# Split-weight and key/value stores moved to the ScalarE DMA queue, next-block norm statistics issued later, and reuse waits of the attention/FFN pools set per tile

A Trainium2 kernel in Tile, reviewed for correctness before it was run.

## The reference

~~~python
import math
import jax, jax.numpy as jnp
from jax import lax
import numpy as np
D_MODEL = 1024
BATCH = 1
SEQ = 2048
DEPTH = 1
CHUNK = 64
N_MEM = 256
MIX_WIDTH = D_MODEL
M_WIDTH = MIX_WIDTH // 2
M_HEADS = 4
M_HDIM = M_WIDTH // M_HEADS
M_CONV = 4
F_BIAS_LO = 3.0
F_BIAS_HI = 6.0
R_WIDTH = MIX_WIDTH - M_WIDTH
R_HDIM = 64
R_HEADS = R_WIDTH // R_HDIM
R_DECAY_LORA = 64
R_AAA_LORA = 64
R_GATE_LORA = 160
DECAY_SCALE = math.exp(-0.5)
X_HEADS = 4
X_HDIM = D_MODEL // X_HEADS
D_FF = 2816
FFN_CONV = 3
NORM_EPS = 1e-6
GN_EPS = 64e-5
M_COLS = 4 * M_WIDTH + 2 * M_HEADS
R_COLS = 3 * R_WIDTH + R_DECAY_LORA + R_AAA_LORA + R_GATE_LORA
IN_COLS = M_COLS + R_COLS
kernel_name = 'hybrid_mlstm_rwkv7_encoder'
def rmsnorm(x, g, eps=NORM_EPS):
    xf = x.astype(jnp.float32)
    y = xf * lax.rsqrt(jnp.mean(xf * xf, -1, keepdims=True) + eps)
    return (y * g.astype(jnp.float32)).astype(x.dtype)
def standardize_heads(y, eps):
    yf = y.astype(jnp.float32)
    mu = jnp.mean(yf, -1, keepdims=True)
    var = jnp.mean(jnp.square(yf - mu), -1, keepdims=True)
    return (yf - mu) * lax.rsqrt(var + eps)
def causal_dwconv(x, w, b):
    width = w.shape[0]
    seq = x.shape[1]
    xp = jnp.pad(x, ((0, 0), (width - 1, 0), (0, 0)))
    y = b
    for j in range(width):
        y = y + xp[:, j:j + seq] * w[j]
    return y
def token_shift(p, mu):
    prev = jnp.pad(p, ((0, 0), (1, 0), (0, 0)))[:, :-1]
    return p + (prev - p) * mu
def mlstm_chunkwise(q, k, v, i_pre, f_pre):
    B, H, S, dh = q.shape
    nc = S // CHUNK
    f32 = jnp.float32
    q = q.astype(f32).reshape(B, H, nc, CHUNK, dh) * (dh ** -0.5)
    k = k.astype(f32).reshape(B, H, nc, CHUNK, dh)
    v = v.astype(f32).reshape(B, H, nc, CHUNK, dh)
    logi = i_pre.astype(f32).reshape(B, H, nc, CHUNK)
    logf = jax.nn.log_sigmoid(f_pre.astype(f32)).reshape(B, H, nc, CHUNK)
    b = jnp.cumsum(logf, -1)
    g = b[..., -1]
    a = g[..., None] - b + logi
    m_loc = jnp.max(a, -1)
    wa = jnp.exp(a - m_loc[..., None])
    c_loc = jnp.einsum('bhclv,bhclk->bhcvk', v * wa[..., None], k)
    n_loc = jnp.einsum('bhcl,bhclk->bhck', wa, k)
    def step(carry, inp):
        c, n, m = carry
        g_c, m_l, c_l, n_l = inp
        m_new = jnp.maximum(g_c + m, m_l)
        s_old = jnp.exp(g_c + m - m_new)
        s_loc = jnp.exp(m_l - m_new)
        c_new = s_old[..., None, None] * c + s_loc[..., None, None] * c_l
        n_new = s_old[..., None] * n + s_loc[..., None] * n_l
        return (c_new, n_new, m_new), (c, n, m)
    init = (jnp.zeros((B, H, dh, dh), f32), jnp.zeros((B, H, dh), f32), jnp.zeros((B, H), f32))
    xs = (jnp.moveaxis(g, 2, 0), jnp.moveaxis(m_loc, 2, 0),
          jnp.moveaxis(c_loc, 2, 0), jnp.moveaxis(n_loc, 2, 0))
    _, (c_prev, n_prev, m_prev) = lax.scan(step, init, xs)
    c_prev = jnp.moveaxis(c_prev, 0, 2)
    n_prev = jnp.moveaxis(n_prev, 0, 2)
    m_prev = jnp.moveaxis(m_prev, 0, 2)
    inter = b + m_prev[..., None]
    causal = jnp.tril(jnp.ones((CHUNK, CHUNK), dtype=bool))
    d = jnp.where(causal, b[..., :, None] - b[..., None, :] + logi[..., None, :], -jnp.inf)
    m_t = jnp.maximum(inter, jnp.max(d, -1))
    s_int = jnp.exp(inter - m_t)
    p = jnp.exp(d - m_t[..., None]) * jnp.einsum('bhctd,bhcsd->bhcts', q, k)
    num = (s_int[..., None] * jnp.einsum('bhcvk,bhctk->bhctv', c_prev, q)
           + jnp.einsum('bhcts,bhcsv->bhctv', p, v))
    den = s_int * jnp.einsum('bhck,bhctk->bhct', n_prev, q) + jnp.sum(p, -1)
    h = num / jnp.maximum(jnp.abs(den), jnp.exp(-m_t))[..., None]
    return h.reshape(B, H, S, dh)
def rwkv7_scan(r, w, k, v, kk, a):
    B, S, H, N = r.shape
    def step(state, inp):
        r_t, w_t, k_t, v_t, kk_t, a_t = inp
        sk = jnp.einsum('bhvk,bhk->bhv', state, kk_t)
        state = (state * w_t[:, :, None, :]
                 - sk[..., None] * (kk_t * a_t)[:, :, None, :]
                 + v_t[..., None] * k_t[:, :, None, :])
        y = jnp.einsum('bhvk,bhk->bhv', state, r_t)
        return state, y
    xs = (jnp.moveaxis(r, 1, 0), jnp.moveaxis(w, 1, 0), jnp.moveaxis(k, 1, 0),
          jnp.moveaxis(v, 1, 0), jnp.moveaxis(kk, 1, 0), jnp.moveaxis(a, 1, 0))
    _, y = lax.scan(step, jnp.zeros((B, H, N, N), jnp.float32), xs)
    return jnp.moveaxis(y, 0, 1)
def hybrid_token_mixer(h, w_in, m_conv_w, m_conv_b, m_gate_b, m_norm_g, r_mu, r_w0, r_w_up,
                       r_a0, r_a_up, r_g_up, r_kk, r_ka, r_rk, r_gn_g, r_gn_b, w_out):
    B, S, _ = h.shape
    f32 = jnp.float32
    p = h @ w_in
    pm, pr = p[..., :M_COLS], p[..., M_COLS:]
    qk = jax.nn.silu(causal_dwconv(pm[..., :2 * M_WIDTH], m_conv_w, m_conv_b))
    q, k = qk[..., :M_WIDTH], qk[..., M_WIDTH:]
    v = pm[..., 2 * M_WIDTH:3 * M_WIDTH]
    o = pm[..., 3 * M_WIDTH:4 * M_WIDTH]
    gates = pm[..., 4 * M_WIDTH:] + m_gate_b
    i_pre, f_pre = gates[..., :M_HEADS], gates[..., M_HEADS:]
    def to_heads(t):
        return t.reshape(B, S, M_HEADS, M_HDIM).transpose(0, 2, 1, 3)
    hm = mlstm_chunkwise(to_heads(q), to_heads(k), to_heads(v),
                         i_pre.transpose(0, 2, 1), f_pre.transpose(0, 2, 1))
    hm = standardize_heads(hm.transpose(0, 2, 1, 3), NORM_EPS).reshape(B, S, M_WIDTH)
    y_m = (jax.nn.sigmoid(o.astype(f32)) * hm * m_norm_g.astype(f32)).astype(h.dtype)
    pr = token_shift(pr, r_mu)
    rr = pr[..., :R_WIDTH]
    kr = pr[..., R_WIDTH:2 * R_WIDTH]
    vr = pr[..., 2 * R_WIDTH:3 * R_WIDTH]
    off = 3 * R_WIDTH
    wd = pr[..., off:off + R_DECAY_LORA]
    off = off + R_DECAY_LORA
    ad = pr[..., off:off + R_AAA_LORA]
    off = off + R_AAA_LORA
    gd = pr[..., off:off + R_GATE_LORA]
    w = jnp.exp(-DECAY_SCALE * jax.nn.sigmoid((r_w0 + jnp.tanh(wd) @ r_w_up).astype(f32)))
    a = jax.nn.sigmoid((r_a0 + ad @ r_a_up).astype(f32))
    g = jax.nn.sigmoid(gd) @ r_g_up
    def rh(t):
        return t.astype(f32).reshape(B, S, R_HEADS, R_HDIM)
    kk = rh(kr * r_kk)
    kk = kk / jnp.maximum(jnp.sqrt(jnp.sum(kk * kk, -1, keepdims=True)), 1e-12)
    kr = kr.astype(f32) * (1.0 + (a - 1.0) * r_ka.astype(f32))
    rr, kr, vr, w, a = rh(rr), rh(kr), rh(vr), rh(w), rh(a)
    yr = rwkv7_scan(rr, w, kr, vr, kk, a)
    yr = (standardize_heads(yr, GN_EPS) * r_gn_g.astype(f32).reshape(R_HEADS, R_HDIM)
          + r_gn_b.astype(f32).reshape(R_HEADS, R_HDIM))
    yr = yr + jnp.sum(rr * kr * r_rk.astype(f32), -1, keepdims=True) * vr
    y_r = (yr.reshape(B, S, R_WIDTH) * g.astype(f32)).astype(h.dtype)
    return jnp.concatenate([y_m, y_r], -1) @ w_out
def mem_cross_attn(h, memn, w_q, w_kv, w_o):
    B, S, _ = h.shape
    M = memn.shape[1]
    q = (h @ w_q).reshape(B, S, X_HEADS, X_HDIM)
    kv = memn @ w_kv
    k = kv[..., :D_MODEL].reshape(B, M, X_HEADS, X_HDIM)
    v = kv[..., D_MODEL:].reshape(B, M, X_HEADS, X_HDIM)
    s = jnp.einsum('bshd,bmhd->bhsm', q, k).astype(jnp.float32) * (X_HDIM ** -0.5)
    pr = jax.nn.softmax(s, -1).astype(v.dtype)
    o = jnp.einsum('bhsm,bmhd->bshd', pr, v).reshape(B, S, D_MODEL)
    return o @ w_o
def conv_glu_ffn(h, w_up, conv_w, conv_b, w_down):
    u = h @ w_up
    gate, val = u[..., :D_FF], u[..., D_FF:]
    gate = causal_dwconv(gate, conv_w, conv_b)
    return (jax.nn.silu(gate) * val) @ w_down
def setup_inputs(seed: int = 0) -> dict:
    key = jax.random.key(seed)
    ks = iter(jax.random.split(key, 48))
    L = DEPTH
    def nrm(shape, scale):
        return jax.random.normal(next(ks), shape, jnp.float32) * scale
    def gain(shape):
        return 1.0 + nrm(shape, 0.02)
    def unif(shape, lo, hi):
        return jax.random.uniform(next(ks), shape, jnp.float32, minval=lo, maxval=hi)
    x = nrm((BATCH, SEQ, D_MODEL), 1.0)
    mem = nrm((BATCH, N_MEM, D_MODEL), 1.0)
    f_bias = jnp.linspace(F_BIAS_LO, F_BIAS_HI, M_HEADS, dtype=jnp.float32)
    m_gate_b = jnp.concatenate([nrm((L, M_HEADS), 0.1), f_bias + nrm((L, M_HEADS), 0.1)], -1)
    return {
        'x': x,
        'mem': mem,
        'norm_mix': gain((L, D_MODEL)),
        'w_in': nrm((L, D_MODEL, IN_COLS), D_MODEL ** -0.5),
        'm_conv_w': nrm((L, M_CONV, 2 * M_WIDTH), M_CONV ** -0.5),
        'm_conv_b': nrm((L, 2 * M_WIDTH), 0.02),
        'm_gate_b': m_gate_b,
        'm_norm_g': gain((L, M_WIDTH)),
        'r_mu': unif((L, R_COLS), 0.0, 1.0),
        'r_w0': unif((L, R_WIDTH), -2.0, 2.0),
        'r_w_up': nrm((L, R_DECAY_LORA, R_WIDTH), R_DECAY_LORA ** -0.5),
        'r_a0': nrm((L, R_WIDTH), 0.1),
        'r_a_up': nrm((L, R_AAA_LORA, R_WIDTH), R_AAA_LORA ** -0.5),
        'r_g_up': nrm((L, R_GATE_LORA, R_WIDTH), R_GATE_LORA ** -0.5),
        'r_kk': 0.85 + nrm((L, R_WIDTH), 0.05),
        'r_ka': 1.0 + nrm((L, R_WIDTH), 0.05),
        'r_rk': nrm((L, R_HEADS, R_HDIM), 0.1),
        'r_gn_g': gain((L, R_WIDTH)),
        'r_gn_b': nrm((L, R_WIDTH), 0.02),
        'w_out': nrm((L, MIX_WIDTH, D_MODEL), MIX_WIDTH ** -0.5),
        'norm_x': gain((L, D_MODEL)),
        'norm_mem': gain((L, D_MODEL)),
        'x_wq': nrm((L, D_MODEL, D_MODEL), D_MODEL ** -0.5),
        'x_wkv': nrm((L, D_MODEL, 2 * D_MODEL), D_MODEL ** -0.5),
        'x_wo': nrm((L, D_MODEL, D_MODEL), D_MODEL ** -0.5),
        'norm_ffn': gain((L, D_MODEL)),
        'f_up': nrm((L, D_MODEL, 2 * D_FF), D_MODEL ** -0.5),
        'f_conv_w': nrm((L, FFN_CONV, D_FF), FFN_CONV ** -0.5),
        'f_conv_b': nrm((L, D_FF), 0.02),
        'f_down': nrm((L, D_FF, D_MODEL), D_FF ** -0.5),
        'norm_final': gain((D_MODEL,)),
    }
def reference(x, mem, norm_mix, w_in, m_conv_w, m_conv_b, m_gate_b, m_norm_g, r_mu, r_w0,
              r_w_up, r_a0, r_a_up, r_g_up, r_kk, r_ka, r_rk, r_gn_g, r_gn_b, w_out,
              norm_x, norm_mem, x_wq, x_wkv, x_wo, norm_ffn, f_up, f_conv_w, f_conv_b,
              f_down, norm_final):
    for l in range(DEPTH):
        h = rmsnorm(x, norm_mix[l])
        x = x + hybrid_token_mixer(h, w_in[l], m_conv_w[l], m_conv_b[l], m_gate_b[l],
                                   m_norm_g[l], r_mu[l], r_w0[l], r_w_up[l], r_a0[l],
                                   r_a_up[l], r_g_up[l], r_kk[l], r_ka[l], r_rk[l],
                                   r_gn_g[l], r_gn_b[l], w_out[l])
        h = rmsnorm(x, norm_x[l])
        memn = rmsnorm(mem, norm_mem[l])
        x = x + mem_cross_attn(h, memn, x_wq[l], x_wkv[l], x_wo[l])
        h = rmsnorm(x, norm_ffn[l])
        x = x + conv_glu_ffn(h, f_up[l], f_conv_w[l], f_conv_b[l], f_down[l])
    return rmsnorm(x, norm_final)
_drawn_inputs = setup_inputs
def setup_inputs(seed=0):
    import zlib
    import numpy as np
    out = dict(_drawn_inputs(seed))
    spreads = {}
    factors = {'norm_mix': 2.95,
     'm_conv_b': 8.0,
     'm_norm_g': 7.728,
     'r_a0': 3.478,
     'r_kk': 8.0,
     'r_gn_g': 8.0,
     'r_gn_b': 7.778,
     'norm_x': 8.0,
     'norm_mem': 8.0,
     'norm_ffn': 4.121,
     'f_conv_b': 6.184,
     'norm_final': 2.902}
    for name, (base, spread) in spreads.items():
        noise = np.random.default_rng([zlib.crc32(name.encode()), seed]).standard_normal(out[name].shape)
        drawn = base * np.exp(spread * noise) if base else spread * noise
        out[name] = __import__('jax').numpy.asarray(drawn.astype(out[name].dtype))
    for name, factor in factors.items():
        out[name] = (out[name] * factor).astype(out[name].dtype)
    return out
~~~

## The kernel before

This version passed the check below.

Parts that the change does not touch are left out, as marked.

~~~python
import math
from contextlib import ExitStack
import numpy as np
import concourse.bacc as bacc
import concourse.bass as bass
import concourse.tile as tile
from concourse import mybir
from concourse._compat import with_exitstack
from concourse.bass_utils import run_bass_kernel_spmd
from concourse.masks import make_identity
F32 = mybir.dt.float32
FR = mybir.dt.float32r
AF = mybir.ActivationFunctionType
ALU = mybir.AluOpType
AX = mybir.AxisListType
PSUM = bass.MemoryType.PSUM
DRAM = bass.MemoryType.DRAM
P = 128
DM = 1024
KT = 8
DFF = 2816
NFF = DFF // P
NMEM = 256
XH = 4
DECAY = math.exp(-0.5)
TB = 512
C = 64
NC_ = TB // C
CM = 128
NEG = -1.0e30
VCOLS = {}
# ... lines 32 to 38 left out
    ):
        VCOLS[name] = (at, n)
        at += n
    return at
NV = _vec_layout()
NWIN = 31
@with_exitstack
def tile_hybrid_encoder(ctx: ExitStack, tc: tile.TileContext, t_in: dict, out: bass.AP, stage: str = "all"):
    nc = tc.nc
    S = t_in["xT"].shape[1]
    HALF = min(1024, S)
    NB = HALF // TB
    const = ctx.enter_context(tc.tile_pool(name="const", bufs=1))
    wpool = ctx.enter_context(tc.tile_pool(name="wpool", bufs=2))
    dram = ctx.enter_context(tc.tile_pool(name="dram", bufs=1, space=DRAM))
    ident = const.tile([P, P], F32, name="ident")
    make_identity(nc, ident)
    vec = const.tile([P, NV], F32, name="vec")
    nc.sync.dma_start(vec, t_in["vec"])
    ones = const.tile([P, 1], F32, name="ones")
    nc.vector.memset(ones, 1.0)
    nhalf = const.tile([P, 8], F32, name="nhalf")
    nc.vector.memset(nhalf, -0.5)
    def align(pool, nbytes):
        t_ = pool.tile([P, nbytes // 4], F32, name="align")
        nc.vector.memset(t_[:, 0:1], 0.0)
    align(const, 480)
    def V(name, j=0):
        at, n = VCOLS[name]
        assert j < n
        return vec[:, at + j:at + j + 1]
    RQ = nc.sync
    WQ = nc.sync
    y_dram = dram.tile([KT, P, S], F32, name="y_dram")
    WB = 4
    def load_raw(src):
        raw = wpool.tile([P, 8, P], F32, tag="wraw", name="wraw", bufs=2)
        WQ.dma_start(raw, src)
        return raw
    def split_w(raw, shape, pool, tags, bufs):
        hi = pool.tile(shape, FR, tag=tags[0], name="whi", bufs=bufs)
        nc.scalar.copy(hi, raw)
        lo = pool.tile(shape, FR, tag=tags[1], name="wlo", bufs=bufs)
        wn[0] += 1
        dve = wn[0] % wld[0] == 0 if wld[0] else False
        (nc.vector if dve else nc.gpsimd).tensor_tensor(lo, raw, hi.bitcast(F32), ALU.subtract)
        return hi, lo
    wld = [12]
    wn = [0]
    def halves():
        return [wpool.tile([P, 2, 4, P], FR, tag="whl", name="whl", bufs=WB) for _ in range(2)]
    def load_w(src, keep=None):
        raw = load_raw(src)
        w = halves()
        for q, t_ in enumerate(w):
            r_ = raw[:, 4 * q:4 * q + 4, :]
            nc.scalar.copy(t_[:, 0], r_)
            wn[0] += 1
            dve = wn[0] % wld[0] == 0 if wld[0] else False
            (nc.vector if dve else nc.gpsimd).tensor_tensor(t_[:, 1], r_, t_[:, 0].bitcast(F32), ALU.subtract)
            if keep is not None:
                WQ.dma_start(keep[q], t_.bitcast(F32))
        return [(t_[:, 0], t_[:, 1]) for t_ in w]
    w_split = dram.tile([NWIN, 2, P, 2, 4, P], F32, name="w_split")
    def load_in(n, blk):
        if blk == 0:
            return load_w(t_in["w_in"][n], w_split[n])
        w = halves()
        for q, t_ in enumerate(w):
            WQ.dma_start(t_.bitcast(F32), w_split[n, q])
        return [(t_[:, 0], t_[:, 1]) for t_ in w]
    pe = [0.0]
    DG = 1
    CF = 0.396
    def mm(out_, lhsT, rhs, **kw):
        m, n_ = int(np.prod(lhsT.shape[1:])), int(np.prod(rhs.shape[1:]))
        pe[0] += n_ / 2.4 if lhsT.dtype == FR else max(m, n_) * CF
        nc.tensor.matmul(out_, lhsT, rhs, **kw)
    def tr(out_, in_, idn):
        pe[0] += 0.83 * 128
        nc.tensor.transpose(out_, in_, idn)
    def dense_g(ps, w, acts, late=False):
        last = len(acts) - 1
        for k, a in enumerate(acts):
            hi, lo = w[k // 4]
            mm(ps, hi[:, k % 4, :], a[:, 0, :], start=(k == 0), stop=False)
            if not late:
                mm(ps, hi[:, k % 4, :], a[:, 1, :], start=False, stop=False)
            mm(ps, lo[:, k % 4, :], a[:, 0, :], start=False, stop=(k == last and not late))
            if k % DG == DG - 1:
                yield 0
        if late:
            for k, a in enumerate(acts):
                mm(ps, w[k // 4][0][:, k % 4, :], a[:, 1, :], start=False, stop=(k == last))
                if k % 3 == 2:
                    yield 0
    def dense(ps, w, acts, n=TB, late=False):
        last = len(acts) - 1
        for k, a in enumerate(acts):
            hi, lo = w[k // 4]
            nc.tensor.matmul(ps, hi[:, k % 4, :], a[:, 0, :n], start=(k == 0), stop=False)
            if not late:
                nc.tensor.matmul(ps, hi[:, k % 4, :], a[:, 1, :n], start=False, stop=False)
            nc.tensor.matmul(ps, lo[:, k % 4, :], a[:, 0, :n], start=False, stop=(k == last and not late))
        if late:
            for k, a in enumerate(acts):
                nc.tensor.matmul(ps, w[k // 4][0][:, k % 4, :], a[:, 1, :n], start=False, stop=(k == last))
    def rsqrt_small(out_, in_, scale, eps, n):
# ... lines 147 to 154 left out
    qk_dram = dram.tile([2, KT, P, 2, 2, NMEM], F32, name="qk_dram")
    vo_dram = dram.tile([KT, 2, P, 2, 4, P], F32, name="vo_dram")
    def kv_prep(kt, sm, T, PQ, PD):
        wld[0] = 2
        ssq = sm.tile([P, 2, 2], F32, name="mssq")
        for j in range(2):
            for hf in range(2):
                xt = T(name="mtok")
                nc.sync.dma_start(xt, t_in["mem"][j * P:(j + 1) * P, hf * TB:(hf + 1) * TB])
                nc.scalar.activation(xt, xt, AF.Square, accum_out=ssq[:, j, hf:hf + 1])
        rs = sm.tile([P, 2], F32, name="mrs")
# ... lines 166 to 171 left out
        for k in range(KT):
            xr = T((P, NMEM), name="mraw")
            nc.sync.dma_start(xr, t_in["memT"][k * P:(k + 1) * P, :])
            nc.vector.scalar_tensor_tensor(xr, xr, V("norm_mem", k), bc, ALU.mult, ALU.mult)
            if k % 2 == 0:
                m2 = kt.tile([P, 2, 2, NMEM], FR, tag="kt", name="mem")
            m_ = m2[:, k % 2]
            split_sbuf(m_[:, 0, :], m_[:, 1, :], xr)
            ms.append(m_)
        def proj_t(src, h):
            t_ = kt.tile([P, 2, 2, NMEM], FR, tag="kt", name="kvT")
            for dt in range(2):
                w = load_w(t_in[src][2 * h + dt])
                ps = PD((P, NMEM), "kps")
                dense(ps, w, ms, NMEM)
                split_psum(t_[:, dt, 0, :], t_[:, dt, 1, :], ps)
            return t_
        def evac(ps):
            hi = T((P, TB), "phi", FR)
            lo = T((P, TB), "plo", FR)
            split_psum(hi, lo, ps)
            return hi.bitcast(F32), lo.bitcast(F32)
        for h in range(XH):
            kT = proj_t("w_k", h)
            wq = [load_w(t_in["w_qT"][2 * h + dt]) for dt in range(2)]
            for kp in range(KT // 2):
                ps = PD((P, 2, NMEM), "qkps")
                for u in range(2):
                    k = 2 * kp + u
                    for dt in range(2):
                        hi, lo = wq[dt][k // 4]
                        c = k % 4
                        nc.tensor.matmul(ps[:, u, :], hi[:, c, :], kT[:, dt, 0, :], start=(dt == 0), stop=False)
                        nc.tensor.matmul(ps[:, u, :], hi[:, c, :], kT[:, dt, 1, :], start=False, stop=False)
                        nc.tensor.matmul(ps[:, u, :], lo[:, c, :], kT[:, dt, 0, :], start=False, stop=(dt == 1))
                for i, t_ in enumerate(evac(ps.rearrange("p u n -> p (u n)"))):
                    nc.sync.dma_start(qk_dram[h // 2, 2 * kp:2 * kp + 2, :, i, h % 2, :].rearrange("k p n -> p k n"),
                                      t_.rearrange("p (k n) -> p k n", k=2))
            vT = proj_t("w_v", h)
            for oc in range(2):
                w = load_w(t_in["w_ov"][2 * h + oc])
                for mt in range(2):
                    ps = PD(name="vops")
                    ms_ = slice(mt * P, (mt + 1) * P)
                    for dt in range(2):
                        hi, lo = (t_.rearrange("p c n -> p (c n)") for t_ in w[dt])
                        nc.tensor.matmul(ps, vT[:, dt, 0, ms_], hi, start=(dt == 0), stop=False)
                        nc.tensor.matmul(ps, vT[:, dt, 0, ms_], lo, start=False, stop=False)
                        nc.tensor.matmul(ps, vT[:, dt, 1, ms_], hi, start=False, stop=(dt == 1))
                    for i, t_ in enumerate(evac(ps)):
                        nc.sync.dma_start(vo_dram[oc * 4:(oc + 1) * 4, h // 2, :, i, (h % 2) * 2 + mt, :].rearrange("c p n -> p c n"),
                                          t_.rearrange("p (c n) -> p c n", c=4))
    def mixer():
        mx = ExitStack()
        kt = mx.enter_context(tc.tile_pool(name="ktA", bufs=8))
        tp0 = mx.enter_context(tc.tile_pool(name="t0A", bufs=11))
        tp = mx.enter_context(tc.tile_pool(name="tA", bufs=1))
        ch = mx.enter_context(tc.tile_pool(name="chA", bufs=4))
        sm = mx.enter_context(tc.tile_pool(name="smA", bufs=2))
        lp = mx.enter_context(tc.tile_pool(name="lpA", bufs=1))
        pers = mx.enter_context(tc.tile_pool(name="persA", bufs=1))
        pp = mx.enter_context(tc.tile_pool(name="ppA", bufs=1, space=PSUM))
        def T(shape=(P, TB), name="t", dt=F32):
            return tp0.tile(list(shape), dt, tag="t", name=name)
        def TM(shape=(P, TB), name="tm"):
            return tp.tile(list(shape), F32, tag="tm", name=name, bufs=9)
        def TS(shape=(P, TB), name="ts"):
            return tp.tile(list(shape), F32, tag="ts", name=name, bufs=TSB)
        def PD(shape=(P, TB), name="pd"):
            return pp.tile(list(shape), F32, tag="pd", name=name, bufs=2)
        def PQ(shape=(P, TB), name="pq"):
            return pp.tile(list(shape), F32, tag="pq", name=name, bufs=2)
        def PM(shape=(P, TB), name="pm"):
            return pp.tile(list(shape), F32, tag="pm", name=name, bufs=2)
        def PY(shape=(P, TB), name="qy"):
            return pp.tile(list(shape), F32, tag="qy", name=name, bufs=1)
        def PU(shape=(P, TB), name="us"):
            return pp.tile(list(shape), F32, tag="us", name=name, bufs=1)
        LQ, LU, LS, LT, LE, LC, LH = 1241, 178, 199, 24394, 1346, 2430, 12050
        LB, LPW, LPA, LSS, LPB, LKR, LPV = 3718, 2651, 17094, 3221, 2104, 1813, 344
        LF, LG, LGD, LQK, LFD, LME, LM1 = 1590, 0, 1147, 3611, 844, 676, 3063
        LM2, LM3, LM4, LMD, LSOLVE = 2779, 438, 1685, 295, 39163
        LATE, PRB, TSB = True, 2, 6
        PMG = PM
        def norm_stats(tok0):
            ssq = sm.tile([P, 4, 2], F32, name="ssq")
            for j in range(4):
                for hf in range(2):
                    xt = T(name="xtok")
                    nc.sync.dma_start(xt, t_in["x"][tok0 + j * P:tok0 + (j + 1) * P, hf * TB:(hf + 1) * TB])
                    nc.scalar.activation(xt, xt, AF.Square, accum_out=ssq[:, j, hf:hf + 1])
            rs = sm.tile([P, 4], F32, name="rs")
# ... lines 264 to 267 left out
        def norm_stats_first():
            xs = []
            for k in range(KT):
                xt = T(name="xtok")
                nc.sync.dma_start(xt, t_in["xT"][k * P:(k + 1) * P, 0:TB])
                xs.append(xt)
            if U0:
# ... lines 275 to 277 left out
        def stats_first(xs):
# ... lines 279 to 289 left out
            rs = sm.tile([P, 4], F32, name="rs")
# ... lines 291 to 294 left out
        def first_scale(st):
# ... lines 296 to 299 left out
            rb0 = pers.tile([P, TB], F32, name="rb0")
            nc.scalar.copy(rb0, bc)
            r0.append(rb0)
        def raw_block(xs):
            hs = []
            for k in range(KT):
                h = kt.tile([P, 2, TB], FR, tag="kt", name="hA")
# ... lines 307 to 310 left out
        def norm_block(tok0, st):
# ... lines 312 to 317 left out
            for k in range(KT):
                h = kt.tile([P, 2, TB], FR, tag="kt", name="hA")
                if xs:
                    xr = xs[k]
                else:
                    xr = T(name="xraw")
                    nc.sync.dma_start(xr, t_in["xT"][k * P:(k + 1) * P, tok0:tok0 + TB])
                nc.vector.scalar_tensor_tensor(xr, xr, V("norm_mix", k), bc, ALU.mult, ALU.mult)
                nc.scalar.copy(h[:, 0, :], xr)
                (nc.vector if k % 2 and xs else nc.gpsimd).tensor_tensor(h[:, 1, :], xr, h[:, 0, :].bitcast(F32), ALU.subtract)
                hs.append(h)
            return hs
        w14 = load_in(14, 0)
        rs = norm_stats_first()
        def cst(shape, name):
            return pers.tile(list(shape), F32, name=name)
        def cstr(shape, name):
            return pers.tile(list(shape), FR, name=name)
        def raw_of(src, rows):
            raw = TM(name="lraw")
            for i, r in enumerate(rows):
                n = r.stop - r.start
                nc.sync.dma_start(raw[i * n:(i + 1) * n], src[r])
            return raw
        top, bot = slice(0, 64), slice(64, 128)
# ... lines 343 to 347 left out
        gup0 = cst((P, 512), "gup0")
        nc.sync.dma_start(gup0, t_in["gup0"])
        gup1 = cstr((96, 512), "gup1")
        raw = raw_of(t_in["gup1"], [slice(0, 32)] * 3)
# ... lines 352 to 362 left out
        PBR = 1
        DL, DO = "fqfqfqfq", "fqfqfqfq"
        W1, W2 = 0, 0
        FE = 0
# ... lines 367 to 375 left out
        dgs = [cst((P, 520), f"dg{u}") for u in range(4)]
        for t_ in dgs:
            nc.gpsimd.memset(t_, 0.0)
        ru = cst((64, 16, 16), "ru")
        nc.vector.memset(ru, 1.0)
# ... lines 381 to 437 left out
        def gates(ps, blkno):
# ... lines 439 to 462 left out
            rl = sm.tile([4, 4], F32, name="rl")
# ... lines 464 to 471 left out
            so = sm.tile([4, 4], F32, name="so")
            nc.vector.tensor_tensor(so, rl, cur[:, 0:4], ALU.add)
            nc.scalar.activation(so, so, AF.Exp)
            gd = dram.tile([4, 2, TB], F32, name=f"gd{blkno}")
            sd = dram.tile([4, 4], F32, name=f"sd{blkno}")
# ... lines 477 to 483 left out
            gc = sm.tile([P, 4, 3, 4], F32, name="gc", bufs=4)
# ... lines 485 to 487 left out
        def rwkv_pre(j, xr, xk, xv, lora):
# ... lines 489 to 510 left out
            nc.scalar.activation(ta, pa, AF.Tanh, scale=0.5, bias=a0h[:, j:j + 1])
            kp = T(name="kp")
            nc.scalar.activation(kp, ta, AF.Identity, scale=kah[:, j:j + 1], bias=omka[:, j:j + 1])
            nc.vector.tensor_tensor(kp, kp, xk, ALU.mult)
            def v3(t_):
                return t_.rearrange("p (c t) -> p c t", t=C)
            nc.vector.scalar_tensor_tensor(ta, ta, 1.0, pinv, ALU.add, ALU.mult)
            kr2 = T((P, TB + 2), name="kr2")
# ... lines 519 to 525 left out
            n2 = sm.tile([P, NC_, 2], F32, name="n2", bufs=3)
# ... lines 527 to 529 left out
            pc = sm.tile([P, NC_], F32, name="pcol", bufs=3)
            nc.gpsimd.tensor_copy(pc, Pt[:, :, C])
            brk = T(name="brk")
            nc.vector.scalar_tensor_tensor(brk, xr, V("rk", j), kp, ALU.mult, ALU.mult)
            pb = PQ(name="pb")
            if PBR:
# ... lines 536 to 546 left out
            nd = dram.tile([4, 2 * NC_, 16, 16], F32, name="nd")
            rd = dram.tile([4, 2 * NC_, 16, 16], F32, name="rd")
            nd2 = dram.tile([2, 2 * NC_, 256], F32, name="nd2")
            rd2 = dram.tile([2, 2 * NC_, 4, 64], F32, name="rd2")
            subs = []
            for s_ in range(2):
# ... lines 553 to 555 left out
                E = ch.tile([P, 4, 2 * C], F32, name="E", bufs=4)
                KR = ch.tile([P, 4, 2 * C], F32, name="KR")
                nc.vector.tensor_tensor(E[:, :, C:], v3(kp)[:, cs4], v3(pinv)[:, cs4], ALU.mult)
                nc.vector.scalar_tensor_tensor(E[:, :, 0:C], v3(xk)[:, cs4], nkk[:, j:j + 1], v3(ta)[:, cs4], ALU.mult, ALU.mult)
                nc.vector.scalar_tensor_tensor(KR[:, :, 0:C], v3(xk)[:, cs4], V("kk", j), Pt[:, cs4, 0:C], ALU.mult, ALU.mult)
                nc.vector.tensor_tensor(KR[:, :, C:], v3(xr)[:, cs4], Pt[:, cs4, 1:], ALU.mult)
                yield LKR
                UV = ch.tile([P, 4, P], F32, name="UV")
# ... lines 564 to 570 left out
                F = ch.tile([P, 8 * 130 + 2], F32, name="F")
# ... lines 572 to 589 left out
                for b in range(2):
                    rs_, cs_ = slice(b * 32, b * 32 + 16), slice(b * 32 + 16, b * 32 + 32)
                    RQ.dma_start(nd2[b, 2 * c0:2 * c0 + 8].rearrange("g (i j) -> i g j", j=16), Fk[rs_, :, cs_])
                subs.append(dict(E=E, KR=KR, F=F, UV=UV))
            return dict(pc=pc, subs=subs, bv=bv, sg0=sg0, sg1=sg1r, j=j, n2=n2, nd=nd, rd=rd, nd2=nd2, rd2=rd2)
        def rwkv_solve(d):
            nd, rd, nd2, rd2 = (d[n] for n in ("nd", "rd", "nd2", "rd2"))
            nu = sm.tile([64, 16, 16], F32, name="nu", bufs=1)
            RQ.dma_start(nu, nd.rearrange("b g i j -> (b g) i j"))
            for i in range(14, -1, -1):
                w = 15 - i
                pr = sm.tile([64, w, w], F32, tag="pr", name="pr", bufs=1)
# ... lines 602 to 605 left out
            l11 = sm.tile([P, 4, 16], F32, name="l11", bufs=1)
            n12 = sm.tile([P, 16, 16], F32, name="n12", bufs=1)
            d22 = sm.tile([P, 16, 16], F32, name="d22", bufs=1)
            G = 2 * NC_
# ... lines 610 to 616 left out
            for rhs in (n12, d22):
                x11 = sm.tile([P, 4, 16], F32, name="x11", bufs=2)
                for i2 in range(2):
                    pr4 = tp.tile([P, 2, 16, 16], F32, tag="pr4", name="pr4", bufs=PRB)
# ... lines 621 to 626 left out
        def rwkv_merge(dp):
            j, subs, n2, rd, rd2 = (dp[n] for n in ("j", "subs", "n2", "rd", "rd2"))
            for s_ in range(2):
# ... lines 630 to 638 left out
                F, E = d["F"][:, 0:8 * 130].rearrange("p (g t) -> p g t", t=130), d["E"]
                for b in range(2):
                    rs_, cs_ = slice(b * 32, b * 32 + 16), slice(b * 32 + 16, b * 32 + 32)
                    RQ.dma_start(Dg[rs_, :, cs_],
                                 rd2[b, 2 * c0:2 * c0 + 8].rearrange("g r (i j) -> (r i) g j", j=16))
                et = [None, None]
                ch8 = [(c, h) for c in range(4) for h in range(2)]
                pt = PMG((32, 8, 32), "pt32")
                for g, (c, h) in enumerate(ch8):
                    tr(pt[:, g, :], Dg[0:32, g, 0:32], ident[0:32, 0:32])
                yield LM1
                tw = sm.tile([64, 8, 32], F32, name="tw")
                nc.scalar.copy(tw[0:32], pt)
                p1 = PMG((64, 8, 32), "p1")
                for g, (c, h) in enumerate(ch8):
                    mm(p1[32:64, g, :], F[0:32, g, 32:64], tw[0:32, g, :], start=True, stop=True)
                yield LM2
                nc.scalar.copy(tw[32:64], p1[32:64])
                p3 = PMG((32, 8, 32), "p3")
                for g, (c, h) in enumerate(ch8):
                    mm(p3[:, g, :], tw[32:64, g, :], Dg[32:64, g, 32:64], start=True, stop=True)
                yield LM3
# ... lines 661 to 673 left out
        def rwkv_seq(d):
            j, pc = d["j"], d["pc"]
            yt = TS((P, 4, P), "yt")
            for cg in range(NC_):
                sd_, c = d["subs"][cg // 4], cg % 4
                KR, F, UV = sd_["KR"], sd_["F"], sd_["UV"]
# ... lines 680 to 689 left out
                q = sm.tile([P, P], F32, name="q")
                nc.scalar.copy(q, qy)
                sp = sm.tile([P, P], F32, name="sp")
# ... lines 693 to 716 left out
        def rwkv_tail(d, yt, tok0):
            j = d["j"]
            GN = 0
            if GN == 0:
                yg = yt.rearrange("p c (h v) -> p (c h) v", h=2)
                mu = sm.tile([P, 8], F32, name="gnmu")
# ... lines 723 to 727 left out
                vr = sm.tile([P, 8], F32, name="gnvr")
# ... lines 729 to 731 left out
            else:
                mvs = sm.tile([P, 4, 2, 2], F32, name="gnmv")
                sts = sm.tile([P, 4, 2, 6], F32, name="gnst")
                vr = sm.tile([P, 8], F32, name="gnvr")
                W = GN
# ... lines 737 to 758 left out
            nc.vector.tensor_tensor(ya, pg, ya, ALU.mult)
            nc.sync.dma_start(y_dram[4 + j, :, tok0:tok0 + TB], ya)
        def conv_qk(ps, idx):
            qc = TM((P, TB + 3), "qc")
# ... lines 763 to 773 left out
        def mlstm(h, q2, k2, xv, og, g, tok0):
# ... lines 775 to 778 left out
            sob = sm.tile([P, 4], F32, name="sob")
# ... lines 780 to 810 left out
            st = sm.tile([P, 4, 6], F32, name="st")
            mv = sm.tile([P, 4, 2], F32, name="mvar")
            den = sm.tile([P, 4], F32, name="den")
# ... lines 814 to 834 left out
        def mlstm_tail(d):
# ... lines 836 to 839 left out
            s_ = sm.tile([P, 4], F32, name="s_")
# ... lines 841 to 850 left out
            nc.vector.tensor_tensor(og, pht.rearrange("p a b -> p (a b)"), og, ALU.mult)
            nc.sync.dma_start(y_dram[h, :, tok0:tok0 + TB], og)
        def proj(wt, hs, late=False, conv=False):
            ps = PD()
            yield from dense_g(ps, wt, hs, late=late)
            if hs is hraw:
                if not r0:
                    first_scale(rs)
                t_ = (TM if conv else T)(name="un")
                nc.vector.tensor_tensor(t_, ps, r0[0], ALU.mult)
                return t_
            return ps
        def block_front(blk, w14, rs):
            h_ = hraw if U0 and blk == 0 else (yield from norm_block(blk * TB, rs))
            x14 = shift((yield from proj(w14, h_, LATE)), 14)
            s1f = x14[0:32]
            nc.scalar.activation(s1f, s1f, AF.Tanh, scale=0.5)
            nc.vector.tensor_scalar(s1f, s1f, 0.5, 0.5, ALU.mult, ALU.add)
            s1 = lp.tile([96, TB], FR, name="sg1", bufs=2)
# ... lines 870 to 874 left out
            x12 = shift((yield from proj(load_in(12, blk), h_)), 12)
            thf = x12[0:64]
            nc.scalar.activation(thf, thf, AF.Tanh)
            tw_ = lp.tile([P, TB], FR, name="tw_")
            nc.scalar.copy(tw_[0:64], thf)
            nc.vector.tensor_tensor(tw_[64:128], thf, tw_[0:64].bitcast(F32), ALU.subtract)
            ta_ = lp.tile([P, TB], FR, name="ta_")
            nc.scalar.copy(ta_[64:128], x12[64:128])
            nc.vector.tensor_tensor(ta_[0:64], x12[64:128], ta_[64:128].bitcast(F32), ALU.subtract)
            x13 = shift((yield from proj(load_in(13, blk), h_)), 13)
            sg0 = lp.tile([P, TB], F32, name="sg0", bufs=2)
            nc.scalar.activation(sg0, x13, AF.Tanh, scale=0.5)
            nc.vector.tensor_scalar(sg0, sg0, 0.5, 0.5, ALU.mult, ALU.add)
            bks[blk]["lora"] = (tw_, ta_, sg0, s1)
        def qkvo(bk, h):
            q2 = conv_qk((yield from proj(load_in(15 + 4 * h, bk["tok0"] // TB), bk["h"], conv=True)), h)
            k2 = conv_qk((yield from proj(load_in(16 + 4 * h, bk["tok0"] // TB), bk["h"], conv=True)), 4 + h)
            xv = TM(name="mv")
            nc.scalar.copy(xv, (yield from proj(load_in(17 + 4 * h, bk["tok0"] // TB), bk["h"], conv=True)))
            og = TM(name="og")
            nc.scalar.activation(og, (yield from proj(load_in(18 + 4 * h, bk["tok0"] // TB), bk["h"], conv=True)), AF.Tanh, scale=0.5)
            nc.vector.tensor_scalar(og, og, 1.0, mngh[:, h:h + 1], ALU.add, ALU.mult)
            return q2, k2, xv, og
        NBLK = S // TB
        NS = 4 * NBLK
        bks, fr, qk, ds, yts, ml = {}, {}, {}, {}, {}, {}
        def st_dense():
            rs_ = rs
            for b in range(NBLK):
                if b == 0:
                    yield from block_front(b, w14, rs_)
                else:
                    yield from block_front(b, load_in(14, b), rs_)
                if b + 1 < NBLK:
                    rs_ = norm_stats((b + 1) * TB)
                nf, nq = 4 * b, 4 * b
                for what in (DL if b + 1 == NBLK else DO):
                    if what == "f":
                        i, j, nf = nf, nf % 4, nf + 1
                        if i > 0:
                            yield ("wait", ("pre", i - 1) if W1 == 0 else ("presub", i - 1, 1), 0)
                        xs = []
                        for which in range(3):
                            xs.append(shift((yield from proj(load_in(3 * j + which, b), bks[b]["h"])), which * 4 + j))
                        fr[i] = xs
                        yield ("set", ("fd", i))
                    else:
                        i, j, nq = nq, nq % 4, nq + 1
                        if i > 0:
                            yield ("wait", ("ml_mid" if W2 < 2 else "pht", i - 1), 0)
                            if W2 == 0:
                                yield ("wait", ("pht", i - 2), 0)
                        qk[i] = yield from qkvo(bks[b], j)
                        yield ("set", ("qk", i))
        def st_gates():
            for b in range(NBLK):
                yield ("wait", ("x14", b), 0)
                yield ("wait", ("pht", b * 4 - 2), 0)
                bks[b]["g"] = yield from gates(bks[b]["x14"], b)
                yield ("set", ("gates", b))
        def st_pre():
            for i in range(NS):
                yield ("wait", ("fd", i), LFD)
                g = rwkv_pre(i % 4, *fr[i], bks[i // 4]["lora"])
                while True:
                    try:
                        y = next(g)
                    except StopIteration as e:
                        ds[i] = e.value
                        break
# ... lines 945 to 982 left out
        def st_ml():
            for i in range(NS):
                if i % 4 == 3 and i + 1 < NS:
                    yield ("wait", ("gates", i // 4 + 1), 0)
                yield ("wait", ("gates", i // 4), LGD)
# ... lines 988 to 998 left out
        def run_streams(streams):
# ... lines 1000 to 1002 left out
            def ready(a):
                if a[2] is None:
                    return a[1]
                k, lat = a[2]
                if any(isinstance(v, int) and v < 0 for v in k[1:]):
                    return a[1]
                return ev[k] + lat if k in ev else float("inf")
# ... lines 1010 to 1012 left out
                if n is None:
                    n = min(range(len(act)), key=lambda q: rd[q])
                    assert rd[n] < float("inf"), [a[2] for a in act]
                    t = rd[n]
                a = act[n]
                a[2] = None
                pe[0] = 0.0
                try:
                    y = next(a[0])
                except StopIteration:
                    act.pop(n)
                    t += pe[0]
                    continue
                t += pe[0]
                a[1] = t
                if isinstance(y, tuple):
                    if y[0] == "set":
                        ev[y[1]] = t
                    else:
                        a[2] = (y[1], y[2])
                else:
                    a[1] = t + y
            return t
        order = dict(a=st_gates, s=st_seq, t=st_tail, m=st_ml, g=st_merge, p=st_pre, d=st_dense)
        run_streams([order[c]() for c in "sgatmpd"])
        kv_prep(kt, sm, T, PQ, PD)
        mx.close()
    mixer()
    wld[0] = 0
    if stage == "mix":
        nc.sync.dma_start(out, y_dram.rearrange("k p t -> (k p) t"))
        return
    ctx.enter_context(tc.block(name="attn_ffn", schedule_with_timeline_sim=True))
    tp = ctx.enter_context(tc.tile_pool(name="tB", bufs=1))
    kt = ctx.enter_context(tc.tile_pool(name="ktB", bufs=32))
    kq = ctx.enter_context(tc.tile_pool(name="kqB", bufs=7))
    sm = ctx.enter_context(tc.tile_pool(name="smB", bufs=3))
    pp = ctx.enter_context(tc.tile_pool(name="ppB", bufs=1, space=PSUM))
    x1_dram = dram.tile([KT, P, S], F32, name="x1_dram")
    align(tp, 320)
    def T(shape=(P, TB), name="t"):
        return tp.tile(list(shape), F32, tag="t", name=name, bufs=6)
    def TQ(shape=(P, TB), name="tq"):
        return tp.tile(list(shape), F32, tag="tq", name=name, bufs=4)
    def K4(shape, name, dt=FR):
        return kt.tile(list(shape), dt, tag="kt", name=name)
    def KQ(shape, name):
        return kq.tile(list(shape), FR, tag="kq", name=name)
    def PD(shape=(P, TB), name="pd"):
        return pp.tile(list(shape), F32, tag="pd", name=name, bufs=7)
    def PQ(shape=(P, TB), name="pq"):
        return pp.tile(list(shape), F32, tag="pq", name=name, bufs=1)
    def sum_sq(acc, x, k, fast=False):
        sq = T(name="sq")
        nc.scalar.activation(sq, x, AF.Square)
        if k == 0:
            return sq
        (nc.vector if fast else nc.gpsimd).tensor_tensor(acc, acc, sq, ALU.add)
        return acc
    def rstd_cols(acc):
        ps = PQ((P, 4), "ssps")
        for j in range(4):
            nc.tensor.matmul(ps[:, j:j + 1], acc[:, j * P:(j + 1) * P], ones, start=True, stop=True)
        rs = sm.tile([P, 4], F32, name="rstd")
        rsqrt_small(rs, ps, 1.0 / DM, 1e-6, 4)
        return rs
    def bcast_rstd(acc):
        rs = rstd_cols(acc)
        bc = PQ(name="bcB")
        for j in range(4):
            nc.tensor.matmul(bc[:, j * P:(j + 1) * P], rs[:, j:j + 1].to_broadcast([P, P]), ident, start=True, stop=True)
        return bc
    def bcast_sbuf(acc):
        bc = sm.tile([P, TB], F32, name="bcs", bufs=2)
        nc.scalar.copy(bc, bcast_rstd(acc))
        return bc
    def load_y(tok0):
        ys = []
        for k in range(KT):
            y = K4((P, 2, TB), "y")
            yr = y[:, 1, :].bitcast(F32)
            nc.sync.dma_start(yr, y_dram[k, :, tok0:tok0 + TB])
            nc.scalar.copy(y[:, 0, :], yr)
            (nc.vector if k % 2 else nc.gpsimd).tensor_tensor(y[:, 1, :], yr, y[:, 0, :].bitcast(F32), ALU.subtract)
            ys.append(y)
        return ys
    def out_proj(tok0, ys=None, between=None):
# ... lines 1100 to 1104 left out
        for d in range(KT):
            w = wo.pop(0) if wo else load_w(t_in["w_out"][d])
            x = T(name="x")
            nc.sync.dma_start(x, t_in["xT"][d * P:(d + 1) * P, ts_])
            ps = PD()
            dense(ps, w, ys, late=d == 0)
# ... lines 1111 to 1114 left out
            nc.vector.scalar_tensor_tensor(h[:, 1, :], x, V("norm_x", d), h[:, 0, :].bitcast(F32), ALU.mult, ALU.subtract)
            nc.sync.dma_start(x1_dram[d, :, ts_], x)
            h2.append(h)
            if d == 0 and between:
                between()
        return dict(tok=ts_, h2=h2, acc=acc, pts=[])
    def row_scales(s_):
        rs = rstd_cols(s_["acc"])
        sc = sm.tile([P, 2, 4], F32, name="scl")
# ... lines 1124 to 1126 left out
    def pre_split(src, shape, name):
        t_ = KQ(shape, name)
        nc.sync.dma_start(t_.bitcast(F32), src)
        return t_
    def scores(s_, pair, between):
        ws = [pre_split(qk_dram[pair, k].rearrange("p s h n -> p s (h n)"), (P, 2, TB), "wqk") for k in range(KT)]
        prs = []
        for jj in range(2):
            scs = [PD(name="sc") for _ in range(2)]
            for k, w in enumerate(ws):
                h = s_["h2"][k]
                for u in range(2):
# ... lines 1139 to 1144 left out
            for u in range(2):
                j = 2 * jj + u
                sc = scs[u].rearrange("p (h n) -> p h n", h=2)
                m = sm.tile([P, 2, 2], F32, name="smax")
# ... lines 1149 to 1158 left out
    def transposed(s_, prs):
        for h in range(2):
            for mt in range(2):
                pt_ = PD(name="ppt")
                for j in range(4):
                    nc.tensor.transpose(pt_[:, j * P:(j + 1) * P], prs[j][:, h, mt * P:(mt + 1) * P], ident)
                pt = K4((P, 2, TB), "pt")
                split_psum(pt[:, 0, :], pt[:, 1, :], pt_)
                s_["pts"].append(pt)
    def attn_out(s_, between):
        x2, h3, acc = [], [], None
        for d in range(KT):
            w = [pre_split(vo_dram[d, q], (P, 2, 4, P), "wvo") for q in range(2)]
            w = [(t_[:, 0], t_[:, 1]) for t_ in w]
            if d % 2 == 0:
                xx = K4((P, 2, TB), "x2", F32)
            x = xx[:, d % 2, :]
            nc.sync.dma_start(x, x1_dram[d, :, s_["tok"]])
            ps = PD()
            dense(ps, w, s_["pts"])
# ... lines 1179 to 1203 left out
    fcars = kq.tile([P, P], F32, tag="fcar", name="fcar", bufs=1)
    nc.gpsimd.memset(fcars, 0.0)
    fcar = [fcars[:, 4 * f:4 * f + 2] for f in range(NFF)]
    GRP = 2
    def ffn(tok0, st, xs, h3, ahead):
        acts = [[] for _ in range(NB)]
        wds = []
        for f in range(NFF):
            wg = load_w(t_in["f_up"][f])
            us = []
            for b in range(NB):
                ps = PD()
                dense(ps, wg, h3[b])
                if f == 0 and b == 0:
                    norm_bc(st[NB - 1])
                    bc3 = [s_["bc3"] for s_ in st]
# ... lines 1220 to 1233 left out
            for b in range(NB):
# ... lines 1235 to 1239 left out
                acts[b].append(a)
            wds.append(split_w(load_raw(t_in["f_down"][f]), [P, 8, P], kq, ("kq", "kq"), 7))
            if f == NFF - 1:
                ahead()
# ... lines 1244 to 1265 left out
    def finish(tok0, xs, bc):
        for d in range(KT):
            eng = nc.vector if d % 3 else nc.gpsimd
            eng.tensor_tensor(xs[d], xs[d], bc, ALU.mult)
            nc.sync.dma_start(out[d * P:(d + 1) * P, tok0:tok0 + TB], xs[d])
    st = [out_proj(0)]
    for hf in range(S // HALF):
# ... lines 1273 to 1354 left out
def kernel(**inputs):
    arrays = layout(**inputs)
    nc = bacc.Bacc("TRN2", target_bir_lowering=False, num_devices=1)
    t_in = {n: nc.dram_tensor(n, v.shape, F32, kind="ExternalInput").ap() for n, v in arrays.items()}
    s = arrays["x"].shape[0]
    out = nc.dram_tensor("outT", (DM, s), F32, kind="ExternalOutput").ap()
# ... lines 1361 to 1366 left out
~~~

## The change

The change takes scratch stores (split weights in the first block, plus the folded query-key and value-output matrices) off the SP queue, so that loads are not issued behind stores waiting on compute. It moves the next block's RMS statistics from just after the block's front to the middle of its dense work, where they compete less with the critical loads. It also asks for per-tile reuse waits in the five attention/FFN pools, so that this phase can start as individual slots of the closed mixer pools come free. The arithmetic is meant to stay the same.

~~~diff
--- before.py
+++ after.py
@@ -68,8 +68,9 @@
         assert j < n
         return vec[:, at + j:at + j + 1]
     RQ = nc.sync
     WQ = nc.sync
+    KEEPQ = nc.scalar
     y_dram = dram.tile([KT, P, S], F32, name="y_dram")
     WB = 4
     def load_raw(src):
         raw = wpool.tile([P, 8, P], F32, tag="wraw", name="wraw", bufs=2)
@@ -96,9 +97,9 @@
             wn[0] += 1
             dve = wn[0] % wld[0] == 0 if wld[0] else False
             (nc.vector if dve else nc.gpsimd).tensor_tensor(t_[:, 1], r_, t_[:, 0].bitcast(F32), ALU.subtract)
             if keep is not None:
-                WQ.dma_start(keep[q], t_.bitcast(F32))
+                KEEPQ.dma_start(keep[q], t_.bitcast(F32))
         return [(t_[:, 0], t_[:, 1]) for t_ in w]
     w_split = dram.tile([NWIN, 2, P, 2, 4, P], F32, name="w_split")
     def load_in(n, blk):
         if blk == 0:
@@ -204,9 +205,9 @@
                         nc.tensor.matmul(ps[:, u, :], hi[:, c, :], kT[:, dt, 0, :], start=(dt == 0), stop=False)
                         nc.tensor.matmul(ps[:, u, :], hi[:, c, :], kT[:, dt, 1, :], start=False, stop=False)
                         nc.tensor.matmul(ps[:, u, :], lo[:, c, :], kT[:, dt, 0, :], start=False, stop=(dt == 1))
                 for i, t_ in enumerate(evac(ps.rearrange("p u n -> p (u n)"))):
-                    nc.sync.dma_start(qk_dram[h // 2, 2 * kp:2 * kp + 2, :, i, h % 2, :].rearrange("k p n -> p k n"),
+                    KEEPQ.dma_start(qk_dram[h // 2, 2 * kp:2 * kp + 2, :, i, h % 2, :].rearrange("k p n -> p k n"),
                                       t_.rearrange("p (k n) -> p k n", k=2))
             vT = proj_t("w_v", h)
             for oc in range(2):
                 w = load_w(t_in["w_ov"][2 * h + oc])
@@ -218,9 +219,9 @@
                         nc.tensor.matmul(ps, vT[:, dt, 0, ms_], hi, start=(dt == 0), stop=False)
                         nc.tensor.matmul(ps, vT[:, dt, 0, ms_], lo, start=False, stop=False)
                         nc.tensor.matmul(ps, vT[:, dt, 1, ms_], hi, start=False, stop=(dt == 1))
                     for i, t_ in enumerate(evac(ps)):
-                        nc.sync.dma_start(vo_dram[oc * 4:(oc + 1) * 4, h // 2, :, i, (h % 2) * 2 + mt, :].rearrange("c p n -> p c n"),
+                        KEEPQ.dma_start(vo_dram[oc * 4:(oc + 1) * 4, h // 2, :, i, (h % 2) * 2 + mt, :].rearrange("c p n -> p c n"),
                                           t_.rearrange("p (c n) -> p c n", c=4))
     def mixer():
         mx = ExitStack()
         kt = mx.enter_context(tc.tile_pool(name="ktA", bufs=8))
@@ -904,12 +905,12 @@
                 if b == 0:
                     yield from block_front(b, w14, rs_)
                 else:
                     yield from block_front(b, load_in(14, b), rs_)
-                if b + 1 < NBLK:
-                    rs_ = norm_stats((b + 1) * TB)
                 nf, nq = 4 * b, 4 * b
-                for what in (DL if b + 1 == NBLK else DO):
+                for n, what in enumerate(DL if b + 1 == NBLK else DO):
+                    if n == 4 and b + 1 < NBLK:
+                        rs_ = norm_stats((b + 1) * TB)
                     if what == "f":
                         i, j, nf = nf, nf % 4, nf + 1
                         if i > 0:
                             yield ("wait", ("pre", i - 1) if W1 == 0 else ("presub", i - 1, 1), 0)
@@ -1042,13 +1043,13 @@
     if stage == "mix":
         nc.sync.dma_start(out, y_dram.rearrange("k p t -> (k p) t"))
         return
     ctx.enter_context(tc.block(name="attn_ffn", schedule_with_timeline_sim=True))
-    tp = ctx.enter_context(tc.tile_pool(name="tB", bufs=1))
-    kt = ctx.enter_context(tc.tile_pool(name="ktB", bufs=32))
-    kq = ctx.enter_context(tc.tile_pool(name="kqB", bufs=7))
-    sm = ctx.enter_context(tc.tile_pool(name="smB", bufs=3))
-    pp = ctx.enter_context(tc.tile_pool(name="ppB", bufs=1, space=PSUM))
+    tp = ctx.enter_context(tc.tile_pool(name="tB", bufs=1, reuse_waits="tile"))
+    kt = ctx.enter_context(tc.tile_pool(name="ktB", bufs=32, reuse_waits="tile"))
+    kq = ctx.enter_context(tc.tile_pool(name="kqB", bufs=7, reuse_waits="tile"))
+    sm = ctx.enter_context(tc.tile_pool(name="smB", bufs=3, reuse_waits="tile"))
+    pp = ctx.enter_context(tc.tile_pool(name="ppB", bufs=1, space=PSUM, reuse_waits="tile"))
     x1_dram = dram.tile([KT, P, S], F32, name="x1_dram")
     align(tp, 320)
     def T(shape=(P, TB), name="t"):
         return tp.tile(list(shape), F32, tag="t", name=name, bufs=6)
~~~

## The check

The check is the build for the chip, then a run in the instruction-level simulator with its race detector on. The run must end, and the outputs must be finite and agree with the reference within bounds. The ways it can end:

A. it passes
B. a data race: two accesses to the same memory (SBUF, PSUM or DRAM) that nothing orders, a PSUM bank conflict among them
C. a semaphore race: a wait that different increments can meet, or an increment or clear that is not ordered with a wait and can change what the wait sees
D. deadlock or hang: instructions wait on each other for ever, whether the build finds the cycle, the simulator stops, or the run times out
E. NaN or inf turns up in an output or on the way
F. wrong values: finite, but they differ from the reference by more than the check allows
G. a read of memory that was never written or still holds another tile's data, or an access out of bounds
H. the build refuses the kernel: no space, an operand or instruction that the hardware rules do not allow, or a check of the builder such as low-precision accumulation
I. the chip stops the program with an error

## The review, before the run

**Per-tile reuse in the second phase (least trusted).** `tB`, `ktB`, `kqB`, `smB` and `ppB` open after `mx.close()` and take over mixer SBUF and PSUM. With `reuse_waits="tile"`, each new tile must wait for every earlier tile whose bytes it covers.
- The hard case is a tile first written in parts by unordered instructions. `xx = K4((P, 2, TB), "x2", F32)` gets two separate DMAs, one per `d % 2`, so both need the wait on the old owner.
- Most other tiles are chained. In `load_y` the DMA fills `y[:, 1, :]`, the ScalarE copy reads it, and the subtraction reads both halves.
- PSUM is full in both phases: `ppA` has 2+2+2+1+1 = 8 banks and `ppB` has 7+1 = 8. Every first PE write lands on a bank that VectorE or ScalarE may still be reading from the mixer.
- These waits are generated by Tile from its access records, and no manual semaphore is touched. Nothing in the shown code hides an access from those records. That the option is accepted and sound rests on the builder.

**Stores on `KEEPQ = nc.scalar`.**
- The source `t_` in `load_w` has its high half written by ScalarE and its low half by GpSimd or VectorE. The DMA needs both, and its read must end before one of the `WB = 4` `whl` slots is reused. It is a recorded access whichever engine issues it.
- `w_split[n, q]` is written in block 0 and read by SP in later blocks. It is a `dram.tile`, so the read-after-write is tracked. The Trainium skill page "DMA: Bandwidth & Descriptors" says that sharing a queue never ordered such a pair; only the completion semaphore does. Losing the common SP queue therefore loses no ordering.
- `qk_dram` and `vo_dram` follow the same argument. Their `phi`/`plo` sources hold `t` slots until the store ends.
- An in-order cycle would need work that the store waits for, such as the subtraction on GpSimd or VectorE, to wait on ScalarE work placed behind the store. The chain is copy, subtraction, store, and the ScalarE work that the subtraction reads from is the earlier copy.
- A plain fp32 copy through `.bitcast(F32)` is legal on ScalarE's hardware DMA path: it neither casts nor accumulates.
- Completion counts with SP and ACT both in flight are Tile's to assign. No handwritten wait exists in the shown code.

**Moved `norm_stats`.**
- `DL` and `DO` both have eight letters, so `n == 4` occurs exactly once per block. The guard `b + 1 < NBLK` leaves out the last block. With S = 2048, `NBLK` = 4 and there are three calls, as before.
- `rs_` is set before the next `block_front(b, load_in(14, b), rs_)`. The loop variable `n` clashes with nothing in `st_dense`.
- `ssq` and `rs` have two slots each. The earlier `rs` has been consumed by that block's front before the new one is written.

**Slots of tag `t` (11).**
- The call now precedes `("wait", ("pre", i - 1))` at the third `f`, so `rwkv_pre(4b+1)` may be part way through and holding `xr`, `xk`, `xv`, `ta`, `kp`, `kr2` and `brk`.
- Each `xtok` needs one slot, is squared in place by ScalarE and is then dead. The eight of them can pass through a single slot.
- The old order already did the like. After the final `fq` of a block, `norm_block` takes eight `xraw` tiles while `rwkv_pre(4b+3)` can be at the same stage, one `q` after its `f`. That passed.
- The `x14` tile is under less pressure now, because the second `q` has waited for `("ml_mid", i - 1)`, which lies behind this block's gates.
- A slot deadlock is possible but not indicated.

**Values and reads.** No operand, scale, index or PSUM start/stop flag changes. The DRAM regions and rearranged layouts of the stores are identical, and no tile grows. No new uninitialised read appears: `ssq` is fully written by the 4×2 accumulator outputs before use.

The remaining risk is mainly the reuse option, then slot order.

A 76%, B 8%, C 3%, D 6%, E 1%, F 1%, G 2%, H 3%, I 0%.

Forecast: A.

## The result

The version passed the check. It also gave the right result on a Trainium2 chip.

## Which parts matter

Each of these was run through the same check:

- the change without its part at lines 100 to 100 (from `WQ.dma_start(keep[q], t_.bitcast(F32))`) of the kernel before: passed the check
- the change without its part at lines 208 to 208 (from `nc.sync.dma_start(qk_dram[h // 2, 2 * kp:2 * kp + 2, :, i, h % 2, :].r`) of the kernel before: passed the check
- the change without its part at lines 1046 to 1050 (from `tp = ctx.enter_context(tc.tile_pool(name="tB", bufs=1))`) of the kernel before: passed the check

## Why

The arithmetic is untouched, so this comes down to ordering and slots. The full change passed. It also passed without the `keep` store's new queue, without the `qk_dram` store's new queue, and without `reuse_waits="tile"`. The `vo_dram` store and the moved `norm_stats` were never left out alone, so the full run vouches for them.

**Stores on ScalarE's queue.** Inside `load_w`, code order is `nc.scalar.copy(t_[:, 0], r_)`, then the subtraction into `t_[:, 1]` on GpSimd or VectorE, then `KEEPQ.dma_start(keep[q], t_.bitcast(F32))`. The store needs both writes. Its read must end before the slot is reused. Tile derives both waits from the recorded accesses, whichever engine issues the DMA.

Each of the 31 windows is stored once, in two halves, and read back in blocks 1 to 3 by `WQ.dma_start(t_.bitcast(F32), w_split[n, q])`. Writer and reader were both on SP and now are not. By the Trainium skill's "DMA: Bandwidth & Descriptors", issuing two DMAs from one queue does not order the second's read after the first's write; the completion semaphore does. So the old arrangement already needed that wait, and `w_split`, `qk_dram` and `vo_dram` are `dram.tile`s that Tile tracks. A kernel counting semaphores by hand would have to recheck its waits here.

A stall on ScalarE is not a cycle either. The store waits for the subtraction, and the ScalarE work that the subtraction itself reads from is a copy placed before the store. The subtraction also needs the load of `raw` and stands behind earlier work on GpSimd or VectorE; the build and the run found no cycle through these. Had the store been placed on ScalarE's queue ahead of the copy that it depends on, with hand-written waits, ScalarE could have blocked itself (not run).

**Moved statistics.** `DL` and `DO` have eight letters, so `n == 4` is met once per block, before the third `f`. With `NBLK` = 4, the guard `b + 1 < NBLK` gives three calls, for blocks 1, 2 and 3. Each sets `rs_` before the next `block_front(b, load_in(14, b), rs_)`. Without the guard, the last call would start at token 2048, past the end of `x`. A test for `n == 8` would never fire, and later blocks would be handed block 0's `rs` (both not run).

In slot order, the eight `xtok` tiles now come after whatever part of `rwkv_pre` for item `4b + 1` has been emitted. Each needs one of the 11 `t` slots, is squared in place and then freed, so one free slot is enough. If the tiles held at that point had filled all 11 and needed a later `t` tile to be released, the build would have found a deadlock. It found none.

**Pool hand-over.** The mixer's PSUM tags take 2+2+2+1+1 = 8 banks and the second phase takes 7+1 = 8, so every bank changes owner. A missing wait could let a matmul write a bank that VectorE or ScalarE still reads. `xx` is first written by two separate DMAs, one per `d % 2`, and each must respect the old owner of its bytes. The race detector and the stale-byte check raised nothing, with the option or without it.

**Not settled.** The exact meaning of `reuse_waits="tile"` is inferred from its name. The pass shows that the race detector found no unordered pair in this schedule, not that the option is safe for every tile written in parts. How many `t` slots were free at the new call, and whether any part saves time, was not shown.

## On a chip

A simulator pass leaves open how the schedule behaves under real DMA and engine timing. The race detector looks for PSUM bank conflicts, but on the chip, by the Trainium skill's "PSUM — Partial Sum Buffer", the hardware neither arbitrates nor stalls on one. Here the chip run also gave the right result, which supports the waits in this schedule but says nothing of another one.

## The review in hindsight

The forecast was right. The deciding step was "Losing the common SP queue therefore loses no ordering": it asked what had ordered the scratch write and its later read before the change, and found that the queue never had. The counts for the moved call, eight letters, one hit per block and three calls, also hold.

Two steps were thinner than they read. "each new tile must wait for every earlier tile whose bytes it covers" states what the option ought to do, and no code or document shown here supports it for `reuse_waits`; the review does say that this rests on the builder. For tag `t` it named seven tiles that may be held but never finished the count against 11. It leaned on the earlier order having passed under similar pressure, which is a good sign but not a proof.

## What to carry to other kernels

When a DMA moves to another issuing engine, first ask what ordered it before. If that was a tracked dependency or a completion semaphore, check that it still covers the DMA on its new queue, that the new engine cannot end up waiting on work queued behind the DMA, and that this engine may issue this kind of transfer; sharing a queue does not order a write before a later read. When a call moves within a static schedule, count how often its condition fires, check that its result is set before the next use, and check that its temporaries still find a slot at the new place in code order.
